# A change to a kernel

A Trainium2 kernel in Tile. Each change is traced through the code before it is run; then its result is given, and at the end why.

## The inputs

From the reference program:

~~~python
D_MODEL = 1024
BATCH = 1
SEQ = 512
DEPTH = 2
HEAD_DIM = 64
N_HEADS_A = D_MODEL // (2 * HEAD_DIM)
N_HEADS_B = D_MODEL // (2 * HEAD_DIM)
N_KV_B = N_HEADS_B // 4
N_HEADS_C = D_MODEL // HEAD_DIM
WINDOW_B = 128
DILATION_PAIRS = ((128, 1), (512, 4), (2048, 16))
BLOCK = 128
D_FF = 4 * D_MODEL
EPS = 1e-6
EVEN_IN_WIDTH = 3 * N_HEADS_A * HEAD_DIM + N_HEADS_B * HEAD_DIM + 2 * N_KV_B * HEAD_DIM
EVEN_MIX_WIDTH = (N_HEADS_A + N_HEADS_B) * HEAD_DIM
ODD_IN_WIDTH = 3 * N_HEADS_C * HEAD_DIM + N_HEADS_C
ODD_MIX_WIDTH = N_HEADS_C * HEAD_DIM
kernel_name = "hybrid_dilated_swa_sink_fox_sqrelu"
_drawn_inputs = setup_inputs
def setup_inputs(seed: int = 0) -> dict:
    key = jax.random.key(seed)
    ks = jax.random.split(key, 18)
    n_even = (DEPTH + 1) // 2
    n_odd = DEPTH // 2
    d = D_MODEL
    def nrm(k, shape, fan_in):
        return jax.random.normal(k, shape, jnp.float32) * fan_in ** -0.5
    def gain(k, shape):
        return 1.0 + 0.02 * jax.random.normal(k, shape, jnp.float32)
    return {
        "x": jax.random.normal(ks[0], (BATCH, SEQ, d), jnp.float32),
        "g_mix": gain(ks[1], (DEPTH, d)),
        "g_mlp": gain(ks[2], (DEPTH, d)),
        "w_in_even": nrm(ks[3], (n_even, d, EVEN_IN_WIDTH), d),
        "a_q_gain": gain(ks[4], (n_even, HEAD_DIM)),
        "a_k_gain": gain(ks[5], (n_even, HEAD_DIM)),
        "b_q_gain": gain(ks[6], (n_even, HEAD_DIM)),
        "b_k_gain": gain(ks[7], (n_even, HEAD_DIM)),
        "b_sinks": 0.5 * jax.random.normal(ks[8], (n_even, N_HEADS_B), jnp.float32),
        "w_out_even": nrm(ks[9], (n_even, EVEN_MIX_WIDTH, d), EVEN_MIX_WIDTH),
        "w_in_odd": nrm(ks[10], (n_odd, d, ODD_IN_WIDTH), d),
        "b_forget": jax.random.uniform(ks[11], (n_odd, N_HEADS_C), jnp.float32, 2.0, 6.0),
        "c_q_gain": gain(ks[12], (n_odd, HEAD_DIM)),
        "c_k_gain": gain(ks[13], (n_odd, HEAD_DIM)),
        "w_out_odd": nrm(ks[14], (n_odd, ODD_MIX_WIDTH, d), ODD_MIX_WIDTH),
        "w_up": nrm(ks[15], (DEPTH, d, D_FF), d),
        "w_down": nrm(ks[16], (DEPTH, D_FF, d), D_FF),
    }
def setup_inputs(seed=0):
    import zlib
    import numpy as np
    out = dict(_drawn_inputs(seed))
    spreads = {}
    factors = {'g_mix': 4.632,
     'a_q_gain': 8.0,
     'a_k_gain': 8.0,
     'b_q_gain': 8.0,
     'b_k_gain': 8.0,
     'c_q_gain': 8.0,
     'c_k_gain': 8.0,
     'b_sinks': 64.0}
    for name, (base, spread) in spreads.items():
        noise = np.random.default_rng([zlib.crc32(name.encode()), seed]).standard_normal(out[name].shape)
        drawn = base * np.exp(spread * noise) if base else spread * noise
        out[name] = __import__('jax').numpy.asarray(drawn.astype(out[name].dtype))
    for name, factor in factors.items():
        out[name] = (out[name] * factor).astype(out[name].dtype)
    return out
~~~

## The kernel

This version passes the check below. Parts that the changes do not touch are left out, as marked.

~~~python
from contextlib import ExitStack
import numpy as np
import concourse.bass as bass
import concourse.tile as tile
from concourse import mybir
from concourse.masks import make_identity
F32 = mybir.dt.float32
F32R = mybir.dt.float32r
BF16 = mybir.dt.bfloat16
I32 = mybir.dt.int32
AF = mybir.ActivationFunctionType
OP = mybir.AluOpType
AX = mybir.AxisListType
PSUM = bass.MemoryType.PSUM
P = 128
S = 512
D = 1024
DC = D // P
NT = S // P
FF = 4096
HD = 64
EPS = 1e-6
BIG = 1e30
HA = 8
HC = 16
RAW = 4
# ... lines 27 to 33 stand in the diff
NORM = 'vgvg'
PSC = 'ggga'
GRAIN = 4
SCENG = ('gg', 'gv', 'vv', 'gv')
STARTPIN = 4
# ... lines 39 to 67 stand in the diff
LAGS = (1, 1, 1)
NB = 86
PAT_MLP = (("act", "dve"),)
PAT_ATT = (('pool', 'dve'), ('pool', 'pool'))
YLO = 'dve'
SSQ = "vector"
def trunk(ctx, tc, x, g_mix, g_mlp, w_in_even, a_q_gain, a_k_gain, b_q_gain, b_k_gain, b_sinks,
          w_out_even, w_in_odd, b_forget, c_q_gain, c_k_gain, w_out_odd, w_up, w_down, out):
    nc = tc.nc
    slopes = (2.0 ** (-8.0 * np.arange(1, 17) / 16)).astype(np.float32)
    consts = ctx.enter_context(tc.tile_pool(name="consts", bufs=1))
    small = ctx.enter_context(tc.tile_pool(name="small", bufs=2))
    act = ctx.enter_context(tc.tile_pool(name="act", bufs=14))
    wp = ctx.enter_context(tc.tile_pool(name="wp", bufs=3))
    ps = ctx.enter_context(tc.tile_pool(name="ps", bufs=1, space=PSUM))
    dram = ctx.enter_context(tc.tile_pool(name="dram", bufs=1, space=bass.MemoryType.DRAM))
    def bank(tag, name):
        return ps.tile([P, 512], F32, tag=tag, bufs=BANKS[tag], name=name)
    def slot(name):
        return act.tile([P, 2, 512], F32R, tag="act", name=name)
    def acc_slot(name):
        return act.tile([P, 2, 512], F32, tag="acc", bufs=4, name=name)
    ident = consts.tile([P, P], F32, name="ident")
    make_identity(nc, ident)
    identb = consts.tile([P, P], BF16, name="identb")
    nc.vector.tensor_copy(identb, ident)
# ... lines 94 to 97 left out
    gcol = consts.tile([P, 40], F32, name="gcol")
# ... lines 99 to 103 left out
    nc.gpsimd.affine_select(out=maskb, in_=maskb, pattern=[[-1, P]], compare_op=OP.is_ge, fill=-BIG,
                            base=0, channel_multiplier=1)
    xsp = dram.tile([DC // 2, P, 2, 512], F32, name="xsp")
# ... lines 107 to 109 left out
    cnt = {"hi": 0, "start": STARTPIN}
    def rsqrt_small(dst, v):
        n = v.shape[2]
        y, t1 = (small.tile([P, NT * 8], F32, tag=f"rsq{i}", name="rsq")[:, :NT * n]
                 .rearrange("p (t h) -> p t h", h=n) for i in range(2))
        b = small.tile([P, NT * 8], I32, tag="rsqb", name="rsqb")[:, :NT * n].rearrange("p (t h) -> p t h", h=n)
        nc.vector.tensor_scalar(b, v.bitcast(I32), 1, None, op0=OP.logical_shift_right)
        nc.vector.tensor_scalar(y.bitcast(I32), b, -1.0, float(0x5f3759df), op0=OP.mult, op1=OP.add)
        for k in range(3):
            nc.vector.scalar_tensor_tensor(t1, v, -0.5, y, op0=OP.mult, op1=OP.mult)
            nc.vector.tensor_mul(t1, t1, y)
            nc.vector.scalar_tensor_tensor(dst if k == 2 else y, t1, 1.5, y, op0=OP.add, op1=OP.mult)
    def col_stats(ms):
        v = small.tile([P, NT], F32, tag="msv", name="msv")
        nc.vector.tensor_scalar(v, ms, 1.0 / D, EPS, op0=OP.mult, op1=OP.add)
# ... lines 125 to 129 left out
    def split(dst_h, dst_l, src, eng, lo="dve"):
        if eng == "act":
            in_order(nc.scalar.copy(dst_h, src))
        elif eng == "pool":
            nc.gpsimd.tensor_scalar(dst_h, src, 1.0, 1.0, op0=OP.mult, op1=OP.mult)
        else:
            nc.vector.tensor_copy(dst_h, src)
        in_order((nc.gpsimd if lo == "pool" else nc.vector).tensor_sub(dst_l, src, dst_h.bitcast(F32)))
    def scale_split(dst_h, dst_l, src, g):
        in_order(nc.scalar.activation(dst_h, src, AF.Copy, scale=g))
        in_order(nc.vector.scalar_tensor_tensor(dst_l, src, g, dst_h.bitcast(F32), op0=OP.mult, op1=OP.subtract))
    def mm3(o, wh, wl, xh, xl, start, stop, pin=False, more=False):
        m = nc.tensor.matmul(o, wh, xh, start=start, stop=False, skip_group_check=more)
        if pin:
            tc.keep_in_program_order(m)
        nc.tensor.matmul(o, wl, xh, start=False, stop=False, skip_group_check=more)
        nc.tensor.matmul(o, wh, xl, start=False, stop=stop, skip_group_check=more)
    def parts(src, eng):
        shape = list(src.shape)
        hi = wp.tile(shape, F32R, tag="whi", bufs=NHI, name="whi")
        lo = wp.tile(shape, F32R, tag="wlo", bufs=NLO, name="wlo")
        split(hi, lo, src, *eng)
        return hi, lo
    def load_w(srcs, w, kw, pat):
        raw = wp.tile([P, kw, w], F32, tag="wraw", bufs=RAW, name="wraw")
        for k, c, src in srcs:
            n, m = src.shape
            nc.sync.dma_start(raw[:, k:k + n // P, c:c + m], src.rearrange("(k p) c -> p k c", p=P))
        m = max(512 // w, 1)
        res = []
        for k in range(0, kw, m):
            cnt["hi"] += 1
            hi, lo = parts(raw[:, k:min(k + m, kw)], pat[cnt["hi"] % len(pat)])
            res += [(hi[:, j], lo[:, j]) for j in range(min(m, kw - k))]
        return res
    def layer_attention(li, hT, w_in, w_out):
        with ExitStack() as c2:
            ap = c2.enter_context(tc.tile_pool(name=f"att{li}", bufs=1, reuse_waits="tile"))
            if li == 0:
# ... lines 169 to 174 left out
            def project(cols, use, ahead=False):
                n = sum(b - a for a, b in cols)
                outs = [bank("pA", f"pj{t}") for t in range(NT)]
# ... lines 178 to 180 left out
                for k0 in range(0, DC, kw):
                    srcs, o = [], 0
                    for a, b in cols:
                        srcs.append((0, o, w_in[k0 * P:(k0 + kw) * P, a:b]))
                        o += b - a
                    ws = load_w(srcs, w, kw, PAT_START if ahead else PAT_ATT)
                    if ahead:
                        yield 0
                    last = k0 + kw == DC
                    for m in range(NT if last else kw):
                        for k, t in ([(k0 + kk, m) for kk in range(kw)] if last else [(k0 + m, t) for t in range(NT)]):
# ... lines 192 to 195 left out
                            hi, lo = ws[kk]
                            nc.tensor.matmul(o, xh, hi[:, :n], start=k == 0, stop=False)
                            nc.tensor.matmul(o, xh, lo[:, :n], start=False, stop=False)
                            nc.tensor.matmul(o, xl, hi[:, :n], start=False, stop=k == DC - 1)
# ... lines 200 to 204 left out
            def norm_heads(outs, nh):
                w = nh * HD
                qk = [ap.tile([P, 2, 512], F32, tag="qk", bufs=4, name="qk") for _ in range(2)]
                ss = small.tile([P, NT, 8], F32, tag="ss", name="ss")
                for t in range(NT):
                    q = qk[t // 2][:, t % 2, :w]
                    nc.scalar.copy(q, outs[t][:, :w])
                    sq = ap.tile([P, 512], F32, tag="sq", bufs=1 + li, name="sq")
                    nc.scalar.activation(sq[:, :w], outs[t][:, :w], AF.Square)
                    nc.vector.reduce_sum(ss[:, t, :nh], sq[:, :w].rearrange("p (h d) -> p h d", d=HD), axis=AX.X)
                v = small.tile([P, NT, 8], F32, tag="ssv", name="ssv")
                for t in range(NT):
                    nc.vector.tensor_scalar(v[:, t, :nh], ss[:, t, :nh], 1.0 / HD, ecol[:, t:t + 1],
                                            op0=OP.mult, op1=OP.add)
# ... lines 219 to 225 left out
            def head_T(qk, off):
                pt = bank("pB", "qkT")
# ... lines 228 to 230 left out
            def prep_q(qk, off):
                pt = head_T(qk, off)
                q = ap.tile([P, 2, 512], F32R, tag="Q", bufs=2, name="Q")
                for h in range(2):
                    r = slice(h * HD, (h + 1) * HD)
                    r2 = slice((1 - h) * HD, (2 - h) * HD)
                    nc.scalar.copy(q[r, h], pt[r])
                    nc.vector.tensor_sub(q[r2, h], pt[r], q[r, h].bitcast(F32))
                return q
            def prep_k(qk, off, g):
                pt = head_T(qk, off)
                ks = []
                for h in range(2):
# ... lines 244 to 246 left out
                    scale_split(k[r, 0], k[r, 1], pt[r], g[r])
                    nc.sync.dma_start(k[r2].bitcast(F32), k[r].bitcast(F32))
                    ks.append(k)
                return ks
            def prep_v(outs, off, nh, i):
                V = vset[i % 2]
                for t in range(NT):
                    src = outs[t][:, off:off + nh * HD].rearrange("p (h d) -> p h d", d=HD)
                    scale_split(V[:, t, :nh, :HD], V[:, t, :nh, HD:], src, rcol[:, t:t + 1])
                return V
            def scores(q, k, j, kind, h, pr):
                bias = ap.tile([P, 512], F32, tag="bias", bufs=2, name="bias")
                if kind == "a":
                    nc.vector.scalar_tensor_tensor(bias, dist, -8.0 * float(slopes[HA + h]), lt, op0=OP.mult, op1=OP.add)
                elif kind == "b":
                    nc.vector.scalar_tensor_tensor(bias[:, :256], dist[:, 256:], -8.0 * float(slopes[h]), lb,
                                                   op0=OP.mult, op1=OP.add)
# ... lines 264 to 268 left out
                for i in range(NT):
                    qs = q[:, j, i * P:(i + 1) * P]
                    s = bank("pB", "S")
# ... lines 272 to 283 left out
                    elif kind == "a":
# ... lines 285 to 287 left out
                    p = ap.tile([P, (i + 1) * P + (4 if i < 2 else 0)], F32, tag=f"P{i}", bufs=2, name="P")
# ... lines 289 to 292 left out
                    nc.vector.tensor_tensor_reduce(
                        out=p[:, :nv], in0=s[:, :nv], in1=b, op0=OP.add, op1=OP.min, scale=-0.125,
                        scalar=nsink[:, h:h + 1] if kind == "b" else 3e38, accum_out=negm[:, i:i + 1])
                    nc.scalar.activation(p[:, :ne], p[:, :ne], AF.Exp, scale=-1.0, bias=negm[:, i:i + 1],
                                         accum_out=den[:, i:i + 1])
                    pr.append(p)
                    nc.vector.reciprocal(rden[:, i:i + 1], den[:, i:i + 1])
                    if PSC[i] == "a":
                        nc.scalar.activation(p[:, :nv], p[:, :nv], AF.Copy, scale=rden[:, i:i + 1])
                    else:
                        eng = nc.gpsimd if PSC[i] == "g" else nc.vector
                        eng.tensor_scalar(p[:, :nv], p[:, :nv], rden[:, i:i + 1], 1.0, op0=OP.mult, op1=OP.mult)
                    yield
            def values(pr, kind, V, vs, yf, j):
                pts = []
                for c in range(NT):
# ... lines 309 to 315 left out
                    if c < 2:
                        d = ap.tile([P, 2, 512 - c * P], F32R, tag=f"PT{c}", bufs=1, name="PT")
                        dst, rhs = d[:, :, :n], d[:, :, :n]
                        cols = slice(c * P, c * P + n)
                    elif c == 2:
                        dst, rhs = p3[:, :, :256], p3[:, :, :256]
                        cols = slice(256, 512)
                    else:
                        dst, rhs = p3[:, :, 384:512], p3[:, :, 256:512]
                        cols = slice(256, 512)
# ... lines 326 to 330 left out
                for n_, c in enumerate((0, 2, 1, 3) if kind == "b" else (0, 1, 2, 3)):
                    rhs, cols = pts[c]
# ... lines 333 to 388 left out
            accs = []
            def out_weights(pairs, c0):
# ... lines 391 to 393 left out
                while k < np_:
# ... lines 395 to 397 left out
                    runs.append((k, 0, w_out[pairs[k] * P:(pairs[m] + 1) * P, c0 * P:c0 * P + w]))
                    k = m + 1
                return load_w(runs, w, np_, PAT_OP)
            def out_part(pairs, first, finish=None, tiles=None):
# ... lines 402 to 404 left out
                for c in range(DC):
# ... lines 406 to 408 left out
                    ws = tiles[c0]
                    cw = slice(e * P, (e + 1) * P)
                    if first and c % 2 == 0:
                        xl = wp.tile([P, 2, 512], F32, tag="wraw", bufs=RAW, name="xl")
                        nc.sync.dma_start(xl, xsp[c // 2])
                        accs.append(acc_slot(f"acc{li}_{c // 2}"))
                    o = bank("pA", "op")
                    for kk, n in enumerate(pairs):
                        mm3(o, ws[kk][0][:, cw], ws[kk][1][:, cw], ys[n][:, 0], ys[n][:, 1], kk == 0, kk == np_ - 1)
                    a = accs[c // 2][:, c % 2]
                    nc.vector.tensor_add(a, o, xl[:, c % 2] if first else a)
                    if finish is not None:
# ... lines 421 to 427 left out
            st = {}
            def v_use(g, i):
                def use(outs):
                    st["v", g] = prep_v(outs, 0, 4, i)
                return use
            def qk_use(key, nh):
                def use(outs):
                    st["qk", key] = norm_heads(outs, nh)
                return use
            def all_of(gen):
                for _ in gen:
                    pass
            if li == 0:
# ... lines 441 to 444 left out
                def att_a(g):
                    def get(p_):
                        qk = st["qk", g]
                        return prep_q(qk, p_ * P), prep_k(qk, 256 + p_ * P, gg[:, 0:1])
                    return attend(get, 256, lambda: st["v", g], lambda j: j, "a", 4 * g, 2, 2 * g)
                def kv_b():
                    def use(outs):
                        st["v", 3] = prep_v(outs, P, 2, 1)
                        st["k", "b"] = norm_heads(outs, 2)
                    return project([(2048, 2304)], use)
                def att_b():
                    def get(p_):
                        if p_ == 0:
                            st["kb"] = prep_k(st["k", "b"], 0, gg[:, 1:2])
                        k = st["kb"][p_ // 2]
                        return prep_q(st["qk", "b"], p_ * P), [k, k]
                    return attend(get, 0, lambda: st["v", 3], lambda j: j // 4, "b", 0, 4, 4)
                first, qk0 = start(ap, hT), qk_a(0)
                for i, n in enumerate((1, 1 + 8 // GRAIN, 1 + 8 // GRAIN, 1 + 8 // GRAIN)):
                    cnt["start"] = i < STARTPIN
                    next(first)
                    for _ in range(n):
                        next(qk0)
                cnt["start"] = False
                for _ in range(8 // GRAIN):
                    next(qk0)
                next(first)
# ... lines 472 to 479 left out
            else:
# ... lines 481 to 489 left out
                def att_c(g):
                    def get(p_):
                        qk = st["qk", g]
                        return prep_q(qk, p_ * P), prep_k(qk, 256 + p_ * P, gg[:, 2:3])
                    return attend(get, 256, lambda: st["v", g], lambda j: j, "c", 4 * g, 2, 2 * g)
# ... lines 495 to 503 left out
            return accs, finish
    def squares(c, a, ssum, pool, on_pool=0):
        if c == 0:
            nc.scalar.activation(ssum, a, AF.Square)
        else:
            sq = pool.tile([P, 512], F32, tag="b", bufs=2, name="sqx")
            nc.scalar.activation(sq, a, AF.Square)
            (nc.gpsimd if c < on_pool else nc.vector).tensor_add(ssum, ssum, sq)
    def token_sums(ssum, pin=False):
        pc = bank("pB", "pc")
        for t in range(NT):
            m = nc.tensor.matmul(pc[:, t:t + 1], ssum[:, t * P:(t + 1) * P], ones[:, :1], start=True, stop=True)
            if pin:
                tc.keep_in_program_order(m)
        return pc[:, :NT]
    def start(ap, hT):
# ... lines 520 to 525 left out
        def gains(rows, n, o):
            pg = bank("pA", "pg")
            nc.tensor.transpose(pg[:, :n], rows[:n, :], ident[:n, :n])
            in_order(nc.vector.tensor_copy(gcol[:, o:o + n], pg[:, :n]))
        def chunk(c):
            pt = bank("pB", "xT")
# ... lines 532 to 536 left out
            h = slot(f"h0_{c}")
            scale_split(h[:, 0], h[:, 1], pt, gcol[:, c:c + 1])
            hT.append(h)
            def spill():
                if c % 2 == 0:
                    xs.append(ap.tile([P, 2, 512], F32, tag="qk", bufs=4, name="xs"))
                nc.scalar.copy(xs[-1][:, c % 2], pt)
                if c % 2:
                    nc.gpsimd.dma_start(xsp[c // 2], xs[-1])
            return spill
        w = bank("pA", "warm")
        for _ in range(WARM):
            nc.tensor.matmul(w[:, :P], identb, identb, start=True, stop=True)
        xs, todo = [], []
# ... lines 551 to 553 left out
        for pair, (half, a, b) in enumerate(XL):
# ... lines 555 to 558 left out
            for c in (2 * pair, 2 * pair + 1):
                todo.append(chunk(c))
# ... lines 561 to 564 left out
            if pair % 2:
                half = pair // 2
                for t in range(NT):
                    junk = ap.tile([P, 512], F32, tag="sq", bufs=1, name="junk")
                    m = nc.scalar.activation(junk, xt[2 * half + t // 2][:, t % 2], AF.Square,
# ... lines 570 to 574 left out
        for i, g in enumerate((a_q_gain, a_k_gain, b_q_gain, b_k_gain, c_q_gain, c_k_gain)):
# ... lines 576 to 584 left out
        nc.vector.tensor_mul(gg, gcol[:, 32:38:2], gcol[:, 33:38:2])
        yield
    def make_tables(ap, dist, lt, lb):
# ... lines 588 to 592 left out
        f = ap.tile([P, 512], F32, tag="sq", bufs=1, name="f")
        nc.vector.tensor_scalar(lt, dist, 128.0, None, op0=OP.is_le)
        for m in (3, 15):
            nc.vector.tensor_scalar(mi, di, m, None, op0=OP.bitwise_and)
            nc.vector.tensor_scalar(f, mi, 0.0, None, op0=OP.is_equal)
            nc.vector.tensor_add(lt, lt, f)
        nc.vector.tensor_scalar(f, dist, 0.0, None, op0=OP.is_ge)
        nc.vector.tensor_mul(lt, lt, f)
        nc.vector.tensor_scalar(f, lt, 0.0, -8.0 * BIG, op0=OP.is_equal, op1=OP.mult)
        for n in (2, 3):
            nc.vector.tensor_scalar(mf, lt, float(n), float(8 * np.log(n)), op0=OP.is_equal, op1=OP.mult)
            nc.vector.tensor_add(f, f, mf)
        nc.vector.tensor_copy(lt, f)
        nc.vector.tensor_scalar(f[:, :256], dist[:, 256:], 0.0, -8.0 * BIG, op0=OP.is_lt, op1=OP.mult)
        nc.vector.tensor_scalar(lb, dist[:, 256:], 128.0, -8.0 * BIG, op0=OP.is_ge, op1=OP.mult)
        nc.vector.tensor_add(lb, lb, f[:, :256])
    def forget(ap, outs):
        z = ap.tile([P, NT, HC], F32, tag="fz", name="fz")
        for t in range(NT):
            nc.vector.scalar_tensor_tensor(z[:, t], outs[t][:, 256:256 + HC], rcol[:, t:t + 1], bfor,
                                           op0=OP.mult, op1=OP.add)
        pz = bank("pB", "pz")
        for t in range(NT):
            nc.tensor.transpose(pz[:HC, t * P:(t + 1) * P], z[:, t], ident)
        e = ap.tile([HC, S], F32, tag="bias", bufs=2, name="fe")
        nc.scalar.activation(e, pz[:HC], AF.Abs)
        nc.scalar.activation(e, e, AF.Exp, scale=-1.0)
        nc.scalar.activation(e, e, AF.Ln, bias=1.0)
        lf = ap.tile([HC, S], F32, tag="bias", bufs=2, name="lf")
        nc.vector.scalar_tensor_tensor(lf, pz[:HC], 0.0, e, op0=OP.min, op1=OP.subtract)
        nc.vector.tensor_scalar_mul(lf, lf, -8.0)
        one = ap.tile([HC, S], F32, tag="sq", bufs=2, name="one")
        nc.vector.memset(one, 1.0)
        cc = ap.tile([HC, S], F32, tag="yf", bufs=1, name="cc")
        nc.vector.tensor_tensor_scan(cc, one, lf, 0.0, op0=OP.mult, op1=OP.add)
        nc.scalar.dma_start(csp, cc)
    def mlp(li, accs, attention_end, last):
# ... lines 630 to 642 stand in the diff
                    tc.keep_in_program_order(m)
            def vec(m):
                pin("v", m)
            def sca(m):
                pin("a", m)
            def pool(m):
                pin("g", m)
# ... lines 650 to 696 stand in the diff
                if last:
                    vec(nc.vector.tensor_scalar(r2col, token_sums(ssum, True), 1.0 / D, EPS, op0=OP.mult, op1=OP.add))
                    vec(nc.vector.reciprocal(r2col, r2col))
                vec(nc.vector.tensor_scalar(ssum, pr, 1.0 / D, EPS, op0=OP.mult, op1=OP.add))
            def scale(a, eng="g"):
                if eng == "v":
                    vec(nc.vector.tensor_mul(a, a, ssum))
                else:
                    pool(nc.gpsimd.tensor_mul(a, a, ssum))
            def scale_residual(dp, eng="gg"):
                for e in range(2):
# ... lines 708 to 714 stand in the diff
                items += [("U", 4 * g + u) for u in range(5, 8)]
            items += [("D", NS, dp) for dp in range(4)]
# ... lines 717 to 723 stand in the diff
            def load(j):
                if j in raws or j >= len(items):
                    return
                it = items[j]
                raws[j] = [wp.tile([P, 4, 256], F32, tag="wraw", bufs=RAW, name="wraw") for _ in range(2)]
                for h in range(2):
                    if it[0] == "D":
                        src = wd[h, :, 4 * it[1]:4 * it[1] + nk(j), it[2] * 256:it[2] * 256 + 256]
                    else:
                        src = w_up[li, h * 512:(h + 1) * 512, it[1] * 256:it[1] * 256 + 256].rearrange(
                            "(k p) c -> p k c", p=P)
                    nc.sync.dma_start(raws[j][h][:, :nk(j)], src)
            def nk(j):
                return 4 - NL if items[j][:2] == ("D", NS) else 4
            def quarter(j, q):
                return raws[j][q % 10 - 1][:, :nk(j), (q // 10 - 1) * P:(q // 10) * P]
            def ws(j, i):
                if (j, i) in sums:
                    return sums[j, i]
# ... lines 743 to 863 stand in the diff
                        halves(s[:, 0], s[:, 1], v[:, e])
                        store[u, e] = s
# ... lines 866 to 872 stand in the diff
                def b_part():
                    s = mp.tile([P, 2, 256], F32R, tag="b11", bufs=5, name="b11")
                    halves(s[:, 0], s[:, 1], v[:, 0, :256])
                    s2 = slot("b2")
                    halves(s2[:, 0], s2[:, 1], v[:, 1])
# ... lines 878 to 888 stand in the diff
            def plan(j):
# ... lines 890 to 928 stand in the diff
            npre = [0]
            for _ in range(PRE0):
                prep(npre[0])
                npre[0] += 1
            catch_up()
            attention_end(finish)
            pinned[0] = True
            for n in range(R + LS):
                early(n)
            for n in range(npre[0], R):
                prep(n)
            catch_up()
# ... lines 941 to 958 stand in the diff
                    f()
                catch_up()
            ss = [store[u, e] for u in range(16 - NL, 16) for e in range(2)]
# ... lines 962 to 968 stand in the diff
                if c % 4 == 0:
                    ws = []
                    for k in range(0, 2 * NL, 2):
                        ws += load_w([(0, 0, w_down[li, (r0 + k) * P:(r0 + k + 2) * P, c * P:(c + 4) * P])], 512, 2, PAT_MLP)
                o = bank("pB", "dn")
                cw = slice(c % 4 * P, c % 4 * P + P)
                for f in range(2 * NL):
                    mm3(o, ws[f][0][:, cw], ws[f][1][:, cw], ss[f][:, 0], ss[f][:, 1], f == 0, f == 2 * NL - 1, f == 0)
                a = accs[c // 2][:, c % 2]
                nc.vector.tensor_add(a, o, a)
                squares(c, a, ssum2, sq_pool, SQP)
                h = slot("hn")
                scale_split(h[:, 0], h[:, 1], a, gcol[:, 8 * (li + 1) + c:8 * (li + 1) + c + 1])
                nh.append(h)
                if c % 2:
                    nc.scalar.dma_start(xsp[c // 2], accs[c // 2])
            col_stats(token_sums(ssum2))
            return nh
    def down_last(li, accs, ss, r2col):
        r0 = FF // P - 2 * NL
        for ch in range(2):
            cs = slice(ch * 512, (ch + 1) * 512)
            ws, rest = [], []
            for k in range(0, 2 * NL, 2):
                ws += load_w([(0, 0, w_down[li, (r0 + k) * P:(r0 + k + 2) * P, cs])], 512, 2, PAT_MLP)
            for m in range(4):
                pt = bank("pB", "fin")
                for c in range(4):
                    nc.tensor.transpose(pt[:, c * P:(c + 1) * P],
                                        accs[2 * ch + c // 2][:, c % 2, m * P:(m + 1) * P], ident)
                if m % 2 == 0:
                    rest.append(act.tile([P, 2, 512], F32, tag="act", name="rest"))
                nc.scalar.activation(rest[m // 2][:, m % 2], pt, AF.Copy, scale=r2col[:, m:m + 1])
            for m in range(4):
                ts = slice(m * P, (m + 1) * P)
                o = bank("pA", "dn")
                for f in range(2 * NL):
                    mm = nc.tensor.matmul(o, ss[f][:, 0, ts], ws[f][0], start=f == 0, stop=False)
                    if f == 0:
                        tc.keep_in_program_order(mm)
                    nc.tensor.matmul(o, ss[f][:, 0, ts], ws[f][1], start=False, stop=False)
                    nc.tensor.matmul(o, ss[f][:, 1, ts], ws[f][0], start=False, stop=f == 2 * NL - 1)
                a = rest[m // 2][:, m % 2]
                nc.vector.scalar_tensor_tensor(a, o, r2col[:, m:m + 1], a, op0=OP.mult, op1=OP.add)
                nc.sync.dma_start(out[0, m * P:(m + 1) * P, cs], a)
    accs, end = layer_attention(0, [], w_in_even[0], w_out_even[0])
    hT = mlp(0, accs, end, False)
    accs, end = layer_attention(1, hT, w_in_odd[0], w_out_odd[0])
    mlp(1, accs, end, True)
_INS = ["x", "g_mix", "g_mlp", "w_in_even", "a_q_gain", "a_k_gain", "b_q_gain", "b_k_gain", "b_sinks",
        "w_out_even", "w_in_odd", "b_forget", "c_q_gain", "c_k_gain", "w_out_odd", "w_up", "w_down"]
def kernel(**inputs):
# ... lines 1021 to 1024 left out
    for name in _INS:
        a = np.ascontiguousarray(inputs[name])
        arrays[f"in_{name}"] = a
        args.append(nc.dram_tensor(f"in_{name}", a.shape, mybir.dt.from_np(a.dtype), kind="ExternalInput").ap())
    o = nc.dram_tensor("out_0", (1, S, D), F32, kind="ExternalOutput").ap()
# ... lines 1030 to 1034 left out
~~~

## The check

Each version is built for the chip and then run in the instruction-level simulator with its race detector on. The run must end, and the outputs must be finite and agree with the reference within bounds. A version can fail by a data race, a semaphore race, a deadlock, NaN or inf, wrong values, a read of memory that it has not written, or a refusal by the build. The simulator fills memory that was never written with NaN and refuses most reads of bytes that still belong to an earlier tile. Tile gives a tile its slot at its first write; tiles of one tag take their slots in the order in which the code first writes them, while other ready work may be reordered; a deadlock over slots is found when the kernel is built.

## Change 1, to the kernel above

~~~diff
--- before.py
+++ after.py
@@ -27,7 +27,7 @@
 NHI = 7
 NLO = 7
 PAT_OP = (('pool', 'pool'), ('pool', 'dve'), ('pool', 'dve'), ('act', 'pool'))
-BTW = ('', '', '12', '0', '', '3q', '', '', '', '', '', '', 's', '', '', '', '', '', '', '')
+SQ = (4, 4, 5, 5, 6, 6, 7, 7, 10)
 R = 6
 PAT_START = (('act', 'dve'), ('act', 'dve'))
 WARM = 24
@@ -39,29 +39,23 @@
 JPIN = 1
 PEPIN = True
 XL = ((0, 0, 256), (0, 256, 512), (1, 0, 512), (1, 0, 0))
-LATES = ()
 RPOS = (-8, 4)
 SQP = 5
 VENG = 'g'
 SC2 = (11, 16, 26, 29)
 SENG = ('vv', 'vv', 'vv', 'gg')
-FINL = ((0, 1, 2, 4, 4), (8, 16, 16, 18, 20))
+SENG_W = 'gggg'
+FINL = ((0, 0, 1, 1, 2), (8, 16, 16, 18, 20))
 NL = 1
-CONV = 3
 UNP = True
 AHEAD = ()
 LD1 = 6
 PRE0 = 3
-PRE = (0, 0, 0, 0, 0, 0, 0, 0)
 LS = 2
-FIN = (0, 1, 1, 3, 4)
-FINC = ((0, 1, 1, 1, 1), (1, 2, 2, 3, 3), (0, 1, 2, 4, 5))
-TLATE = 1
-SCALE = (9, 13, 17, 23)
-RELU = 'va'
+FIN = (0, 0, 1, 1, 2)
+FIND = (0, 1, 1, 3, 4)
+SCALE = (13, 16, 20, 24)
 PINS = 'pgva'
-LOD = 1
-COD = 1
 TENG = 'gvgg'
 BANKS = {'pA': 4, 'pB': 4}
 LEADS = (0.0, 0.0, -0.16, 0.33, -0.3, -0.23, -0.09)
@@ -630,13 +624,7 @@
         with ExitStack() as c2:
             mp = c2.enter_context(tc.tile_pool(name=f"mlp{li}", bufs=1, reuse_waits="tile"))
             ssum = consts.tile([P, 512], F32, tag="ssum", name="ssum")
-            x7 = mp.tile([P, 2, 4, 7 * 256], F32R, tag="x7", name="x7")
-            col = {n: i * 256 for i, n in enumerate(("b11", "b21", "b22", "t1", "t3", "t2", "t4"))}
-            x12 = [slot("b12") for _ in range(2)]
-            def xs(name, n=256):
-                return lambda k, part: x7[:, part, k, col[name]:col[name] + n]
-            def b12(k, part):
-                return x12[k // 2][:, part, k % 2 * 256:k % 2 * 256 + 256]
+            xin = mp.tile([P, 2, DC, 512], F32R, tag="xin", name="xin")
             pinned = [False]
             def pin(flag, m):
                 if flag in PINS and (pinned[0] or not UNP):
@@ -650,47 +638,25 @@
             late = []
             def halves(dst_h, dst_l, src):
                 sca(nc.scalar.copy(dst_h, src))
-                lo = lambda: vec(nc.vector.tensor_sub(dst_l, src, dst_h.bitcast(F32)))
-                if LOD:
-                    late.append(lo)
-                else:
-                    lo()
+                late.append(lambda: vec(nc.vector.tensor_sub(dst_l, src, dst_h.bitcast(F32))))
             def catch_up():
                 fs = list(late)
                 late.clear()
                 for f in fs:
                     f()
             def finish(c, a):
-                g = gcol[:, 16 + 8 * li + c:17 + 8 * li + c]
-                k = c % 4
-                if c < 4:
-                    scale_split(xs("b11")(k, 0), xs("b11")(k, 1), a[:, :256], g)
-                    scale_split(b12(k, 0), b12(k, 1), a[:, 256:], g)
-                else:
-                    scale_split(xs("b21", 512)(k, 0), xs("b21", 512)(k, 1), a, g)
+                scale_split(xin[:, 0, c], xin[:, 1, c], a, gcol[:, 16 + 8 * li + c:17 + 8 * li + c])
                 if c == LD1:
                     load(1)
-                for _ in range(PRE[c]):
-                    prep(npre[0])
-                    npre[0] += 1
                 catch_up()
             def t_sums(b, t):
-                b11, b12_, b21, b22 = (b[:, i // 2, i % 2 * 256:i % 2 * 256 + 256] for i in range(4))
+                b11, b12, b21, b22 = (b[:, i // 2, i % 2 * 256:i % 2 * 256 + 256] for i in range(4))
                 t1, t3, t2, t4 = (t[:, i // 2, i % 2 * 256:i % 2 * 256 + 256] for i in range(4))
-                for e, (o, x, y) in zip(TENG, ((t1, b12_, b11), (t3, b22, b12_), (t2, b22, t1), (t4, b21, t2))):
+                for e, (o, x, y) in zip(TENG, ((t1, b12, b11), (t3, b22, b12), (t2, b22, t1), (t4, b21, t2))):
                     if e == "v":
                         vec(nc.vector.tensor_sub(o, x, y))
                     else:
                         pool(nc.gpsimd.tensor_sub(o, x, y))
-            def operands(k):
-                h, t = (act.tile([P, 2, 512], F32, tag="act", name=n) for n in ("h", "t"))
-                for i in range(2):
-                    c = k + 4 * i
-                    sca(nc.scalar.activation(h[:, i], accs[c // 2][:, c % 2], AF.Copy,
-                                             scale=gcol[:, 16 + 8 * li + c:17 + 8 * li + c]))
-                t_sums(h, t)
-                halves(xs("t1", 512)(k, 0), xs("t1", 512)(k, 1), t[:, 0])
-                halves(xs("t2", 512)(k, 0), xs("t2", 512)(k, 1), t[:, 1])
             def mean_squares():
                 pr = bank("pB", "r2")
                 tc.keep_in_program_order(nc.tensor.matmul(pr, ones, ssum, start=True, stop=True))
@@ -708,7 +674,7 @@
                     scale(accs[dp][:, e], eng[e])
             r2col = small.tile([P, NT], F32, tag="r2col", name="r2col")
             NS = 3
-            items = [("C" if u < CONV else "U", u) for u in range(4)]
+            items = [("U", u) for u in range(4)]
             for g in range(NS):
                 items.append(("U", 4 * g + 4))
                 items += [("D", g, dp) for dp in range(4)]
@@ -717,7 +683,7 @@
             pos, first = [], []
             for j, it in enumerate(items):
                 first.append(len(pos))
-                pos += [(j, p) for p in range(4 if it[0] == "C" else 7)]
+                pos += [(j, p) for p in range(4 if it[0] == "U" else 7)]
             NP = len(pos)
             raws, sums, ready, res, store = {}, {}, {}, {}, {}
             wd = w_down[li].rearrange("(u e p) c -> e p u c", e=2, p=P)
@@ -743,121 +709,78 @@
                 if i in (2, 4):
                     ws(j, i // 2 if i == 2 else 2)
                 s = sums[j, i] = mp.tile([P, 4, P], F32, tag=f"s{i}", bufs=1, name="s")[:, :nk(j)]
-                if i == 1:
-                    m = nc.gpsimd.tensor_add(s, quarter(j, 21), quarter(j, 22))
-                elif i == 2:
-                    m = nc.gpsimd.tensor_sub(s, sums[j, 1], quarter(j, 11))
-                elif i == 3:
-                    m = nc.gpsimd.tensor_sub(s, quarter(j, 11), quarter(j, 21))
+                op, x, y = {1: (OP.add, quarter(j, 21), quarter(j, 22)), 2: (OP.subtract, sums.get((j, 1)), quarter(j, 11)),
+                            3: (OP.subtract, quarter(j, 11), quarter(j, 21)),
+                            4: (OP.subtract, quarter(j, 12), sums.get((j, 2)))}[i]
+                if SENG_W[i - 1] == "v":
+                    vec(nc.vector.tensor_tensor(s, x, y, op=op))
                 else:
-                    m = nc.gpsimd.tensor_sub(s, quarter(j, 12), sums[j, 2])
-                pool(m)
+                    pool(nc.gpsimd.tensor_tensor(s, x, y, op=op))
                 return s
-            LATE = ((11, "b11", "X"), (12, "b21", "X"), (4, "b22", "W"), (2, "t2", "Y"), (1, "t1", "Z"), (3, "t3", "Y"),
-                    (22, "t4", "Y"))
             ORDER = ((11, "b11", "X"), (2, "t2", "Y"), (1, "t1", "Z"), (3, "t3", "Y"), (12, "b21", "X"), (22, "t4", "Y"),
                      (4, "b22", "Z"))
-            def step(j, p):
-                return (LATE if items[j] in LATES else ORDER)[p]
             def early(n):
                 if n < NP:
                     j, p = pos[n]
                     load(j)
-                    if items[j][0] != "C" and step(j, p)[0] < 10:
-                        ws(j, step(j, p)[0])
+                    if items[j][0] == "D" and ORDER[p][0] < 10:
+                        ws(j, ORDER[p][0])
             def prep(n):
                 if n >= NP:
                     return
                 j, p = pos[n]
-                if items[j][0] == "C":
+                if items[j][0] == "U":
                     src = quarter(j, (11, 12, 21, 22)[p])
                 else:
-                    i = step(j, p)[0]
+                    i = ORDER[p][0]
                     src = quarter(j, i) if i > 10 else ws(j, i)
                 hi = wp.tile([P, 4, P], F32R, tag="whi", bufs=NHI, name="whi")
                 lo = wp.tile([P, 4, P], F32R, tag="wlo", bufs=NLO, name="wlo")
                 halves(hi[:, :nk(j)], lo[:, :nk(j)], src)
                 ready[n] = hi, lo
-            def direct(j, p, hi, lo):
+            def up(j, p, hi, lo):
                 if p % 2 == 0:
-                    res[j, p] = bank("pA", "up")
+                    res[j, p] = bank(("pA", "pB")[j % 2], "up")
                 o = res[j, p - p % 2]
                 for k in range(4):
-                    st = p % 2 == 0 and k == 0
-                    cols = [(o, xs("b21", 512))] if p % 2 else [(o[:, :256], xs("b11")), (o[:, 256:], b12)]
-                    for w, part, end in ((hi, 0, False), (lo, 0, False), (hi, 1, k == 3 and p % 2)):
-                        for i, (oc, b) in enumerate(cols):
-                            m = nc.tensor.matmul(oc, w[:, k], b(k, part), start=bool(st and i == 0 and w is hi and part == 0),
-                                                 stop=bool(end), skip_group_check=True)
-                            if k == 0 and part == 0 and w is hi:
-                                pin("p", m)
-            def direct_end(j, p):
+                    x = xin[:, :, 4 * (p % 2) + k]
+                    mm3(o, hi[:, k], lo[:, k], x[:, 0], x[:, 1], p % 2 == 0 and k == 0, bool(p % 2 and k == 3),
+                        "p" in PINS and k == 0 and pinned[0])
+            def up_end(j, p):
                 if p == 0:
-                    if items[j][1] < 2:
-                        res[j] = act.tile([P, 2, 512], F32, tag="act", name="u")
-                    else:
-                        res[j] = mp.tile([P, 2, 512], F32, tag="u", bufs=1, name="u")
+                    res[j] = mp.tile([P, 2, 512], F32, tag="u", bufs=2, name="u")
                 if p % 2:
                     sca(nc.scalar.activation(res[j][:, p // 2], res[j, p - 1], AF.Relu))
             def product(j, p, hi, lo):
                 it = items[j]
-                _, name, bk = step(j, p)
+                _, name, bk = ORDER[p]
                 new = (j, bk) not in res
                 if new:
                     res[j, bk] = bank(("pA", "pB")[j % 2], bk)[:, :256]
                 o = res[j, bk]
                 for k in range(nk(j)):
-                    b = (lambda part: xs(name)(k, part)) if it[0] == "U" else store[4 * it[1] + k][name]
+                    b = store[4 * it[1] + k][name]
                     mm3(o, hi[:, k], lo[:, k], b(0), b(1), new and k == 0, k == nk(j) - 1, "p" in PINS and k == 0, not new)
             def combine(j, p):
-                it = items[j]
-                i, _, bk = step(j, p)
+                i, _, bk = ORDER[p]
                 o = res[j, bk]
-                if it[0] == "U":
-                    if i == 11:
-                        u = res[j] = mp.tile([P, 2, 512], F32, tag="u", bufs=1, name="u")
-                        m1, u2, u3 = res[j, "m"] = [mp.tile([P, 256], F32, tag=n, bufs=1, name=n) for n in ("m1", "u2", "u3")]
-                        sca(nc.scalar.copy(m1, o))
-                    u = res[j]
-                    m1, u2, u3 = res[j, "m"]
-                    late_w = res.get((j, "W"))
-                    if i == 2:
-                        vec(nc.vector.tensor_add(u2, o, m1))
-                        if late_w is not None:
-                            vec(nc.vector.tensor_add(u2, late_w, u2))
-                    elif i == 3:
-                        vec(nc.vector.tensor_add(u3, o, m1))
-                        vec(nc.vector.tensor_add(u[:, 1, 256:], res[j, "Z"], u3))
-                    elif i == 12:
-                        sca(nc.scalar.copy(u[:, 0, :256], o))
-                    elif i == 22:
-                        vec(nc.vector.tensor_add(u[:, 1, :256], o, m1))
-                    elif i == (4 if late_w is None else 1):
-                        vec(nc.vector.tensor_add(u[:, 0, 256:], o, u2))
+                a = accs[items[j][2]]
+                if i == 11:
+                    m1 = mp.tile([P, 256], F32, tag="m1", bufs=1, name="m1")
+                    sca(nc.scalar.copy(m1, o))
+                    for e, t in ((0, 1), (1, 1), (1, 0)):
+                        x = a[:, e, t * 256:t * 256 + 256]
+                        pool(nc.gpsimd.tensor_add(x, x, m1))
                 else:
-                    a = accs[it[2]]
-                    if i == 11:
-                        m1 = mp.tile([P, 256], F32, tag="m1", bufs=1, name="m1")
-                        sca(nc.scalar.copy(m1, o))
-                        for e, t in ((0, 1), (1, 1), (1, 0)):
-                            x = a[:, e, t * 256:t * 256 + 256]
-                            pool(nc.gpsimd.tensor_add(x, x, m1))
-                    else:
-                        e, t = {2: (0, 1), 1: (1, 1), 3: (1, 1), 12: (0, 0), 22: (1, 0), 4: (0, 1)}[i]
-                        x = a[:, e, t * 256:t * 256 + 256]
-                        vec(nc.vector.tensor_add(x, o, x))
+                    e, t = {2: (0, 1), 1: (1, 1), 3: (1, 1), 12: (0, 0), 22: (1, 0), 4: (0, 1)}[i]
+                    x = a[:, e, t * 256:t * 256 + 256]
+                    vec(nc.vector.tensor_add(x, o, x))
             def unit_end(j):
                 u = items[j][1]
                 v = res[j]
-                conv = items[j][0] == "C"
-                def relu():
+                def square():
                     for e in range(2):
-                        if conv or RELU[e] == "a":
-                            if not conv:
-                                sca(nc.scalar.activation(v[:, e], v[:, e], AF.Relu))
-                            sca(nc.scalar.activation(v[:, e], v[:, e], AF.Square))
-                        else:
-                            vec(nc.vector.scalar_tensor_tensor(v[:, e], v[:, e], 0.0, v[:, e], op0=OP.max, op1=OP.mult))
+                        sca(nc.scalar.activation(v[:, e], v[:, e], AF.Square))
                 if u >= 16 - NL:
                     def whole(e):
                         s = slot("s")
@@ -866,7 +789,7 @@
                     def scaled(e):
                         if not last:
                             scale(v[:, e], VENG)
-                    return [relu, lambda: scaled(0), lambda: scaled(1), lambda: whole(0), lambda: whole(1)]
+                    return [square, lambda: scaled(0), lambda: scaled(1), lambda: whole(0), lambda: whole(1)]
                 def tsum():
                     t = res[j, "t"] = mp.tile([P, 2, 512], F32, tag="t", bufs=1, name="t")
                     t_sums(v, t)
@@ -878,11 +801,14 @@
                     store[u] = {"b11": lambda part: s[:, part], "b21": lambda part: s2[:, part, :256],
                                 "b22": lambda part: s2[:, part, 256:]}
                 def t_part(i):
-                    s = slot("t13" if i == 0 else "t24")
+                    if i and u % 4 == 0 and u:
+                        s = mp.tile([P, 2, 512], F32R, tag="t24", bufs=2, name="t24")
+                    else:
+                        s = slot("t13" if i == 0 else "t24")
                     halves(s[:, 0], s[:, 1], res[j, "t"][:, i])
                     for n, o in ((("t1", 0), ("t3", 256)), (("t2", 0), ("t4", 256)))[i]:
                         store[u][n] = lambda part, o=o: s[:, part, o:o + 256]
-                return [relu, tsum, b_part, lambda: t_part(0), lambda: t_part(1)]
+                return [square, tsum, b_part, lambda: t_part(0), lambda: t_part(1)]
             todo = {}
             def at(n, f):
                 todo.setdefault(n, []).append(f)
@@ -890,39 +816,28 @@
                 if items[j][0] == "D":
                     return
                 u = items[j][1]
-                ps = unit_end(j)
-                j1 = max(j + 1, min(CONV, 2))
-                n0 = first[j1] if j1 < len(items) else NP
-                offs = FINC[u] if u < len(FINC) else FIN if u < 15 - NL else FINL[u - 15 + NL]
-                for i, f in enumerate(ps):
-                    n = n0 + offs[i]
-                    if u % 4 == 0 and u and i == 4:
-                        n = first[j + 5] + TLATE
-                    at(n, f)
-            for w, n in zip(BTW, range(len(BTW))):
-                for x in w:
-                    if x == "q":
-                        for c in range(DC):
-                            at(n, lambda c=c: squares(c, accs[c // 2][:, c % 2], ssum, sq_pool))
-                    elif x == "s":
-                        at(n, mean_squares)
-                    else:
-                        at(n, lambda k=int(x): operands(k))
+                n0 = first[j + 1]
+                offs = FINL[u - 15 + NL] if u >= 15 - NL else FIND if u % 4 == 0 and u else FIN
+                for i, f in enumerate(unit_end(j)):
+                    at(n0 + offs[i], f)
+            class sq_pool:
+                @staticmethod
+                def tile(shape, dt, tag=None, bufs=None, name=None):
+                    return mp.tile([P, 512], F32, tag="sq", bufs=2, name=name)
+            for c in range(DC):
+                at(SQ[c], lambda c=c: squares(c, accs[c // 2][:, c % 2], ssum, sq_pool))
+            at(SQ[-1], mean_squares)
             for dp in range(4):
-                at(first[2] + SCALE[dp], lambda dp=dp: scale_residual(dp, SCENG[dp]))
+                at(SCALE[dp], lambda dp=dp: scale_residual(dp, SCENG[dp]))
                 if not last:
                     at(first[-4] + SC2[dp], lambda dp=dp: scale_residual(dp, SENG[dp]))
             if not last:
                 at(first[RPOS[0]] + RPOS[1], lambda: vec(nc.vector.reciprocal(ssum, ssum)))
-            class sq_pool:
-                @staticmethod
-                def tile(shape, dt, tag=None, bufs=None, name=None):
-                    return mp.tile([P, 2, 512], F32, tag="t", bufs=1, name=name)[:, 0]
             def end(n):
                 if n < 0:
                     return
                 j, p = pos[n]
-                (direct_end if items[j][0] == "C" else combine)(j, p)
+                (up_end if items[j][0] == "U" else combine)(j, p)
                 if n + 1 == NP or pos[n + 1][0] != j:
                     plan(j)
             early(0)
@@ -941,18 +856,13 @@
             for n, (j, p) in enumerate(pos):
                 early(n + R + LS)
                 hi, lo = ready.pop(n)
-                (direct if items[j][0] == "C" else product)(j, p, hi, lo)
-                if COD:
-                    end(n - 1)
-                    catch_up()
-                else:
-                    catch_up()
-                    end(n)
+                (up if items[j][0] == "U" else product)(j, p, hi, lo)
+                end(n - 1)
+                catch_up()
                 prep(n + R)
                 for f in todo.pop(n, []):
                     f()
-            if COD:
-                end(NP - 1)
+            end(NP - 1)
             catch_up()
             for n in sorted(todo):
                 for f in todo[n]:
@@ -962,7 +872,7 @@
             if last:
                 down_last(li, accs, ss, r2col)
                 return None
-            ssum2 = mp.tile([P, 2, 512], F32, tag="u", bufs=1, name="ssum2")[:, 0]
+            ssum2 = mp.tile([P, 2, 512], F32, tag="u", bufs=2, name="ssum2")[:, 0]
             nh = []
             r0 = FF // P - 2 * NL
             for c in range(DC):
~~~

### Trace

1. Hunks in order.
- H1: `BTW` becomes `SQ`, the positions of `squares` and `mean_squares`.
- H2: drops `CONV`, `LATES`, `PRE` and others; adds `SENG_W`, `FIND`; retimes `FINL`, `FIN`, `SCALE`.
- H3: `x7` and the two `x12` act slots become `xin`, [P,2,8,512] F32R, in `mp`.
- H4: `halves` always defers the low part; `finish` writes `xin[:, :, c]`; `operands` is removed.
- H5, H6: all up items are "U" with 4 positions; "D" keeps 7.
- H7: `ws` is table-driven; `up`/`up_end` replace `direct`, with banks alternating `pA`/`pB`; tag `u` has bufs 2; `combine` keeps only the D branch; `square`.
- H8, H9: `t_part(1)` takes `mp` tag `t24` (bufs 2) for u = 4, 8, 12.
- H10: new `plan`; `sq_pool` moves to tag `sq`, bufs 2; `SCALE` is absolute.
- H11, H12: loop dispatch; `ssum2` on `u`, bufs 2.

2. Positions. Items: U0..U4 at 0,4,8,12,16; D0 at 20,27,34,41; U5..U7 at 48,52,56; U8 at 60; D1 at 64..91; U9..U11 at 92,96,100; U12 at 104; D2 at 108..135; U13..U15 at 136,140,144; D3 at 148,155,162,169; NP = 176. `end(n-1)` runs before `todo.pop(n)`, so `plan(j)` at n = `first[j+1]` still fires offset 0 in that trip. The last item is D, so `first[j + 1]` stays in range.

3. Up product. `quarter(j, q)` picks half `q%10-1`, columns `q//10-1`: 11 is rows 0..511 with columns 0..127, 12 is rows 512..1023 with the same columns. `x = xin[:, :, 4 * (p % 2) + k]` gives chunks 0..3 for even p and 4..7 for odd p, matching. `start` is true only at p even, k = 0; `stop` only at p odd, k = 3: one group of 512 columns per bank. `up_end` writes Relu into `res[j][:, p // 2]` at p = 1, 3, and `square` follows. Every `xin` chunk is written by `finish(c)` inside `attention_end(finish)`, before the loop.

4. `ws` table. The dict evaluates `sums.get((j, 1))`, which may be None but is unused unless i = 2, where `ws(j, 1)` ran first; i = 4 runs `ws(j, 2)` first. Same operands as before, SBUF only, on gpsimd, which is legal.

5. Residual scale against `squares` and the down adds. `squares` read `accs` at 4..7, `mean_squares` at 10, `scale_residual` at 13, 16, 20, 24. D(0,dp) first adds into `accs[dp]` at `end(20+7dp)`, run at n = 21, 28, 35, 42. Each scale precedes its add. The reciprocal sits at `first[-8] + 4`: items 24..31 are the last eight, item 24 is D(2,3) at 129, so 133. U15's `scaled` falls at 148+16 = 164, SC2 at 159..177; 177 exceeds NP and runs in the trailing `sorted(todo)` loop. All come after 133.

6. Is `store[u][name]` filled, low half included, before `product` reads it? `ORDER` reads b11, t2, t1, t3, b21, t4, b22. For U4, `FIND` gives square 20, tsum and b_part 21, t_part 23, 24; D0 reads only `store[0..3]`. U3 with `FIN` finishes at 18, before 20. U7 finishes at 62, before 64. D3 has nk = 3 and reads 12..14. U14 = 15−NL uses `FINL[0]`: n0 = 144, done at 146, lows caught up at 147, before 148. U13 is done at 142. Closed.

7. Tag `u`, 2 slots. U(j) is first written at `end(first+1)`, and freed after b_part's low at `first[j+1]+2`. U(j+2) first writes 6 positions after `first[j+1]`. U15's tile is read until `whole(1)` at 168, low at 169, and `ssum2` is first written after the loop while U14's slot is long free. Tag `t` (1 slot): tsum of U0 at 4, last low at 7; tsum of U1 at 8. Tag `sq` is now separate, and each tile is read by its own add.

8. Tag `act`, 14 slots. Per unit: `b2`, `t13`, `t24`. U0..U3 hold 12. U4 adds `b2` at 21 and `t13` at 23, giving 14; its `t24` goes to `mp`, which keeps the count at 14 while D0 reads all of group 0 until 47. Previously that part was delayed past D0 by `TLATE`. U5's `b2` at 53 comes after release. Group 1 holds 2 + 9 = 11, U8 adds 2: 13. Group 3 holds 2 + 6 = 8, plus two `s` at 166, 168, then 8 `hn` after D3 releases. The `hT` slots are read only by projections in attention, which precede. `t24` in `mp`: U4 lives to 91, U8 is written at 68, U12 at 112 takes U4's slot. Tag `b11` (5): four plus U4's, as before. No slot cycle appears.

9. PSUM. Each U item uses 2 banks of 4 in its tag; D uses X, Y, Z. Item 3 (`pB`) holds banks over 12..16; `mean_squares` at 10 takes `r2` and, when last, `pc` from `pB`, with item 1's banks freed at n = 8. D(0,0), j = 5, is on `pB`, U4 on `pA`. Each bank is read one position after its last matmul. Pinned matmuls follow code order on PE, and their Relu reader on ACT precedes later `halves` copies, so the pins agree with the data order.

10. SBUF in `mp`, KiB per partition. Before: `x7` 2·4·1792·4 B = 56, `u` 4, `m1`,`u2`,`u3` 3, `s1..s4` 8, `t` 4, `b11` 10: 85. After: `xin` 32, `u` 8, `m1` 1, `s` 8, `t` 4, `b11` 10, `t24` 8, `sq` 4: 75. The pool shrinks by 10.

11. Tag `wraw`, RAW = 4, two tiles per item. `early(n + 8)` loads two U items ahead now that every U item is 4 positions long. Before the loop items 0 and 1 are loaded, by `early(0)` and by `load(1)` in `finish`. At n = 0 item 2 loads, needing item 0's slots, whose readers prep(0..3) were already issued. At n = 4 item 3 needs item 1's slots, read by prep(4..7); prep(7) is issued at n = 1, its low at n = 2. At n = 12 D(0,0) loads, needing item 3's slots; prep(15) was issued at n = 9. `ws(5, ..)` follows on Pool. At n = 40 U5 loads while D(0,2) preps ended at n = 34. The old C items had the same 4-position stride only for u < 3, but the counts above hold for all. `whi`/`wlo`: 6 ahead plus the current one makes 7 = NHI.

12. Removed blocks. `operands`, the U branch of `combine` and `PRE` preps carried no manual waits; their tiles vanish with their readers. `npre` remains defined. `mm3` in `up` passes `more=False`, and its group is not interleaved with another in that bank. Lines 929..940 are partly printed only through the diff context; nothing printed refers to a removed name.

13. Weighing. No step produced a fault: indices match, stores precede reads, space falls, and the up product is now the direct three-term form. The riskiest new point is `act` reaching exactly 14 slots at position 23, closed by `if i and u % 4 == 0 and u:` sending `t24` to `mp`. A slot deadlock through the pinned order is the residual risk. The forecast is a pass.

Verdict before the run: it passes the check (chance of passing: 85 in 100).

### Result

The version passed the check. It also gave the right result on a Trainium2 chip.

## Why change 1 passed

A near version deadlocked:

~~~text
DeadlockException: Deadlock detected!
Tile sqx_3133 (needed by I-3134, InstActivation from kernel.py::504) is waiting for a slot of tag 't' of pool 'mlp0' (bufs=1); all of that tag's slots are held by t_3111.
Tile wraw_3198 (needed by I-3200, InstDMACopy from kernel.py::701) is waiting for a slot of tag 'wraw' (without tag= or offset=, a tile's tag is its name) of pool 'wp' (bufs=4); all of that tag's slots are held by wraw_3013, wraw_3083, wraw_3084, wraw_3197.
If the tiles on a line above must be live at the same time, raise bufs= for their tag or give some of them another tag.
  line 940, in kernel: with tile.TileContext(nc) as tc:
~~~

From that version to this one:

~~~diff
--- before.py
+++ after.py
@@ -46,5 +46,5 @@
 SENG = ('vv', 'vv', 'vv', 'gg')
 SENG_W = 'gggg'
-FINL = ((0, 1, 2, 4, 4), (8, 16, 16, 18, 20))
+FINL = ((0, 0, 1, 1, 2), (8, 16, 16, 18, 20))
 NL = 1
 UNP = True
@@ -824,5 +824,5 @@
                 @staticmethod
                 def tile(shape, dt, tag=None, bufs=None, name=None):
-                    return mp.tile([P, 2, 512], F32, tag="t", bufs=1, name=name)[:, 0]
+                    return mp.tile([P, 512], F32, tag="sq", bufs=2, name=name)
             for c in range(DC):
                 at(SQ[c], lambda c=c: squares(c, accs[c // 2][:, c % 2], ssum, sq_pool))
~~~

The fragile place is the scratch tile of `squares`. `SQ` puts the squares at positions 4 to 7, and `FIN` keeps unit 0's `t` tile (`tag="t", bufs=1`) live over the same span: `tsum` at 4, `t_part` at 5 and 6, last low half at 7. The line `mp.tile([P, 512], F32, tag="sq", bufs=2, name=name)` gives the squares their own slots.

The near version kept `tag="t"`. Its message shows `sqx_3133` waiting for the one slot, held by `t_3111`. Likely this is the square of c = 2 at position 5, written before the pinned `halves` copies that read `t`. Those copies likely may not pass it on ScalarE; the semantics of `keep_in_program_order` are not printed. The `wraw_3198` wait is likely a consequence: the low half of `prep(11)` at position 6 stands behind the stalled `ssum` add.

The rule comes from the message: tiles that must be live together need more `bufs` or another tag. The kernel before the change shared `tag="t"` safely, because `'3q'` issued all squares at position 5 and the first `tsum` came at 8 + 1 = 9. The chip run confirms the result of this version only.

The trace in hindsight. Step 7 decided it: it dated tag `t` at 4 to 7 and noted "Tag `sq` is now separate", without tracing what sharing would cause. Step 13 ranked `act` at 14 slots riskiest; the near run blames tag `t`.

Step 8 is false in "U4 lives to 91": the last read of that `t24` tile is `t4` at p = 5 of the item starting at 85, so 90. Step 12 is also wrong to list lines 929 to 940 as partly printed only through the diff context: the kernel above prints all twelve of them.

Steps 3 and 8 rested on left-out lines (`finish` called for every chunk, `hT` readers ending in attention). Step 9 rested on unprinted pin semantics. The pass settles the doubt about a slot deadlock through pinned order, and the counts for `act`, `wraw` and `whi`.

To carry over. When a retiming moves the users of a tag shared at `bufs=1`, list each tile's first write and last read by position. Check that no new tile is first written between an earlier tile's write and that tile's pinned readers on the same engine.
